# A change to a kernel

A Trainium2 kernel in raw Bass. Each change is traced through the code before it is run; then its result is given, and at the end why.

## The inputs

From the reference program:

~~~python
D_MODEL = 2048
BATCH = 1
SEQ = 256
DEPTH = 1
HEAD_DIM = 128
D_MIX = D_MODEL
N_MIX_HEADS = D_MIX // HEAD_DIM
N_GMLP_GROUPS = N_MIX_HEADS // 4
N_RET_HEADS = (N_MIX_HEADS - N_GMLP_GROUPS) // 2
N_MLA_HEADS = N_MIX_HEADS - N_GMLP_GROUPS - N_RET_HEADS
RET_WIDTH = N_RET_HEADS * HEAD_DIM
MLA_WIDTH = N_MLA_HEADS * HEAD_DIM
GMLP_WIDTH = N_GMLP_GROUPS * HEAD_DIM
Q_LORA_RANK = D_MODEL // 4
KV_LORA_RANK = 512
QK_NOPE_DIM = 128
QK_ROPE_DIM = 64
V_HEAD_DIM = HEAD_DIM
QK_HEAD_DIM = QK_NOPE_DIM + QK_ROPE_DIM
CHUNK = 128
BLOCK_Q = 128
D_FF = ((8 * D_MODEL // 3 + 255) // 256) * 256
ROPE_BASE = 10000.0
EPS = 1e-6
IN_SIZES = [RET_WIDTH, RET_WIDTH, RET_WIDTH, RET_WIDTH,
            Q_LORA_RANK, KV_LORA_RANK, QK_ROPE_DIM,
            GMLP_WIDTH, GMLP_WIDTH]
IN_SPLITS = [int(s) for s in np.cumsum(IN_SIZES)[:-1]]
D_IN = int(sum(IN_SIZES))
kernel_name = "hybrid_retention_mla_gmlp_swiglu"
_drawn_inputs = setup_inputs
def setup_inputs(seed: int = 0) -> dict:
    key = jax.random.key(seed)
    ks = jax.random.split(key, 20)
    f32 = jnp.float32
    def w(k, shape, fan_in):
        return jax.random.normal(k, shape, f32) * (fan_in ** -0.5)
    def gain(k, shape):
        return 1.0 + 0.02 * jax.random.normal(k, shape, f32)
    L = DEPTH
    tri = jnp.tril(jnp.ones((CHUNK, CHUNK), f32))
    w_s = jax.random.normal(ks[10], (L, N_GMLP_GROUPS, CHUNK, CHUNK), f32) * (CHUNK ** -0.5) * tri
    return {
        "x": jax.random.normal(ks[0], (BATCH, SEQ, D_MODEL), f32),
        "positions": jnp.broadcast_to(jnp.arange(SEQ, dtype=jnp.int32), (BATCH, SEQ)),
        "attn_norm": gain(ks[1], (L, D_MODEL)),
        "w_in": w(ks[2], (L, D_MODEL, D_IN), D_MODEL),
        "mla_q_norm": gain(ks[3], (L, Q_LORA_RANK)),
        "w_uq": w(ks[4], (L, Q_LORA_RANK, N_MLA_HEADS * QK_HEAD_DIM), Q_LORA_RANK),
        "mla_kv_norm": gain(ks[5], (L, KV_LORA_RANK)),
        "w_ukv": w(ks[6], (L, KV_LORA_RANK, N_MLA_HEADS * (QK_NOPE_DIM + V_HEAD_DIM)), KV_LORA_RANK),
        "gmlp_v_norm": gain(ks[7], (L, GMLP_WIDTH)),
        "gmlp_w_s": w_s,
        "gmlp_b_s": 1.0 + 0.02 * jax.random.normal(ks[11], (L, N_GMLP_GROUPS, CHUNK), f32),
        "mix_norm": gain(ks[12], (L, D_MIX)),
        "w_out": w(ks[13], (L, D_MIX, D_MODEL), D_MIX),
        "ffn_norm": gain(ks[14], (L, D_MODEL)),
        "w_gate": w(ks[15], (L, D_MODEL, D_FF), D_MODEL),
        "w_up": w(ks[16], (L, D_MODEL, D_FF), D_MODEL),
        "w_down": w(ks[17], (L, D_FF, D_MODEL), D_FF),
        "final_norm": gain(ks[18], (D_MODEL,)),
    }
def setup_inputs(seed=0):
    import zlib
    import numpy as np
    out = dict(_drawn_inputs(seed))
    spreads = {}
    factors = {'mla_q_norm': 6.444,
     'mla_kv_norm': 4.258,
     'gmlp_v_norm': 8.0,
     'gmlp_b_s': 8.0,
     'mix_norm': 4.099,
     'ffn_norm': 4.75,
     'final_norm': 2.828}
    for name, (base, spread) in spreads.items():
        noise = np.random.default_rng([zlib.crc32(name.encode()), seed]).standard_normal(out[name].shape)
        drawn = base * np.exp(spread * noise) if base else spread * noise
        out[name] = __import__('jax').numpy.asarray(drawn.astype(out[name].dtype))
    for name, factor in factors.items():
        out[name] = (out[name] * factor).astype(out[name].dtype)
    return out
~~~

## The kernel

This version passes the check below. Parts that the changes do not touch are left out, as marked.

~~~python
from contextlib import ExitStack
import numpy as np
import concourse.bass as bass
from concourse import mybir
F32 = mybir.dt.float32
F32R = mybir.dt.float32r
I32 = mybir.dt.int32
ACT = mybir.ActivationFunctionType
ALU = mybir.AluOpType
AX = mybir.AxisListType
P = 128
TOK = 2
D = 2048
KT = D // P
COLS = 512
KC = 4
RING = 4
AHEAD = 3
# ... lines 19 to 21 left out
D_FF = 5632
FS = D_FF // COLS
HKT = D_FF // P
# ... lines 25 to 31 left out
FF0 = 66
FB = KT // 2
DN0 = FF0 + FS * FB
# ... lines 35 to 40 stand in the diff
OUT_ORDER = [(0, 0), (1, 0), (0, 1), (1, 1), (0, 2), (1, 2), (0, 3), (1, 3)] + [
    (s, g) for s in (2, 3) for g in range(4)]
READERS = {"rt": "a", "rs": "v", "ro": "a", "cq": "av", "ck": "av", "pt": "a",
# ... lines 44 to 74 left out
    return sum(engine in READERS[u[0]] for u in ORDER[:n + 1])
def build(nc, t):
    with ExitStack() as ctx:
        base = (nc.sbuf_base + 31) // 32 * 32
        def at(name, offset, shape, dt=F32):
            return nc.alloc_sbuf_tensor_at(name, [P, *shape], dt, offset=base + offset)
        def sem(name):
            return ctx.enter_context(nc.semaphore(name))
        K = 1024
        raw = [at(f"raw{i}", 8 * K * i, [KC, COLS]) for i in range(RING)]
        w_lo = [at(f"w_lo{i}", 8 * K * i, [KC, COLS], F32R) for i in range(RING)]
        w_hi = [at(f"w_hi{i}", 32 * K + 8 * K * i, [KC, COLS], F32R) for i in range(RING)]
        t_sum = [at(f"t_sum{i}", 64 * K + 8 * K * i, [4, COLS]) for i in range(2)]
        t_lo = [at(f"t_lo{i}", 64 * K + 8 * K * i, [4, COLS], F32R) for i in range(2)]
        t_hi = [at(f"t_hi{i}", 80 * K + 8 * K * i, [4, COLS], F32R) for i in range(2)]
        xin = at("xin", 96 * K, [TOK, D])
# ... lines 91 to 94 left out
        for p in range(FB):
            blocks = [7, P] if p in SUMS else [2, 2 * P]
            size = 4 * blocks[0] * blocks[1]
            xp_hi.append(at(f"xp_hi{p}", offset, blocks, F32R))
            xp_lo.append(at(f"xp_lo{p}", offset + size, blocks, F32R))
            offset += 2 * size
        H0 = 153 * K
        assert offset <= H0
        hid = at("hid", H0, [HKT, 2 * P])
# ... lines 104 to 111 stand in the diff
        cqT_hi, cqT_lo = at("cqT_hi", H0 + 12 * K, [4, 2 * P], F32R), at("cqT_lo", H0 + 28 * K, [4, 2 * P], F32R)
        Z0 = 64 * K
        z_ret = at("z_ret", Z0, [TOK, 3072])
# ... lines 115 to 147 left out
        cos_r = at("cos_r", SG, [TOK, P])
        sin_r = at("sin_r", SG + 1 * K, [TOK, P])
        cos_m = at("cos_m", SG + 2 * K, [TOK, PE_W])
# ... lines 151 to 159 stand in the diff
        inv = at("inv", SM + 1280, [96])
        S = at("stats", SM + 1664, [192])
        pos_i = at("pos_i", SM + 2432, [TOK], I32)
        assert base + SM + 2464 <= nc.sbuf_usable_end
# ... lines 164 to 169 left out
        eps, pos_f = stat(1), stat(TOK)
        smax, nmax, psums, rinv = stat(2), stat(2), stat(2), stat(6)
        ss_x2, ss_x3 = stat(8), stat(8)
        class Norm:
            def __init__(self, name, n):
                self.ss, self.rms, self.r = stat(n), stat(n), stat(n)
                self.squared = sem(f"{name}_squared")
                self.summed = sem(f"{name}_summed")
                self.rooted = sem(f"{name}_rooted")
                self.ready = sem(f"{name}_rstd")
        nx, ncq, nck, nx2, nx3 = (Norm(n, TOK) for n in ("x", "cq", "ck", "x2", "x3"))
# ... lines 181 to 183 left out
        ps = ctx.enter_context(nc.psum_tensor("ps", [P, 8, 512], F32))
        bank = [ps[:, i, :] for i in range(8)]
# ... lines 186 to 188 left out
        raw_in = [sem(f"raw_in{i}") for i in range(4)]
        half_in = [sem("half_in0"), sem("half_in1")]
        half_hi, half_lo, warm_set = sem("half_hi"), sem("half_lo"), sem("warm_set")
        hi_ready, lo_ready = sem("hi_ready"), sem("lo_ready")
        chunk_used = sem("chunk_used")
        xT_in = [sem(f"xT_in{i}") for i in range(4)]
        x_in = [sem("x_in0"), sem("x_in1")]
        xT_hi_made, xT_made = sem("xT_hi_made"), sem("xT_made")
        gains_in, ident_in, consts_in, causal_in, pos_in = (
            sem(n) for n in ("gains_in", "ident_in", "consts_in", "causal_in", "pos_in"))
        ws_in, vgain_in, fnorm_in = sem("ws_in"), sem("vgain_in"), sem("fnorm_in")
        eps_set = sem("eps_set")
        unit_filled = sem("unit_filled")
        unit_act, unit_dve = sem("unit_act"), sem("unit_dve")
        acc_done, acc_free = sem("acc_done"), sem("acc_free")
        first_free = sem("first_free")
        xs_filled, xs_sum, xs_hi, xs_made = sem("xs_filled"), sem("xs_sum"), sem("xs_hi"), sem("xs_made")
        sum_step, tops_hi = sem("sum_step"), sem("tops_hi")
        mix_done, mix_first, mix_step = sem("mix_done"), sem("mix_first"), sem("mix_step")
# ... lines 208 to 215 stand in the diff
        pool_step, dve_step = sem("pool_step"), sem("dve_step")
        rotated, silu_g, ret_ready = sem("rotated"), sem("silu_g"), sem("ret_ready")
        cq_scaled, ck_scaled = sem("cq_scaled"), sem("ck_scaled")
        kpe_put, pe_rotated = sem("kpe_put"), sem("pe_rotated")
        masked, exped, inverted = sem("masked"), sem("exped"), sem("inverted")
        ws_masked, gv_ready, gm_sum = sem("ws_masked"), sem("gv_ready"), sem("gm_sum")
        mla_ready, gm_ready = sem("mla_ready"), sem("gm_ready")
        gained, scaled_act, scaled_dve = sem("gained"), sem("scaled_act"), sem("scaled_dve")
        table_set, out_done = sem("table_set"), sem("out_done")
        ACC_C, ACC_G, ACC_O = 10, 16, 20
        DONE_C, DONE_G, DONE_O = 6, 9, 11
        x_v = t["x"].rearrange("b (t p) c -> p (b t) c", p=P)
# ... lines 228 to 234 stand in the diff
                return C_W[(n - C0) // 4]
            return 384 if UQ0 <= n < UKV0 else COLS
        block = ctx.enter_context(nc.Block())
        @block.sync
        def _(sp):
            def load(n, slot, src):
                sp.wait_ge(chunk_used, n - (RING - 1))
                k, c = src.shape[1], src.shape[2]
                sp.dma_start(raw[slot][:, 0:k, 0:c], src).then_inc(raw_in[slot], 16)
            for n in range(4):
                sp.dma_start(xT_raw[:, 4 * n:4 * n + 4, :], xT_v[:, 4 * n:4 * n + 4, :]).then_inc(xT_in[n], 16)
                if n < 2:
                    sp.dma_start(raw[n][:, 0:2, :], w["w_in"][:, 4 * n:4 * n + 2, 0:COLS]).then_inc(half_in[n], 16)
                    sp.dma_start(raw[n][:, 2:4, :], w["w_in"][:, 4 * n + 2:4 * n + 4, 0:COLS]).then_inc(raw_in[n], 16)
                else:
                    sp.dma_start(raw[n][:], w["w_in"][:, 4 * n:4 * n + 4, 0:COLS]).then_inc(raw_in[n], 16)
            with sp.Fori(1, 6) as i:
                col = sp.snap(i * COLS)
# ... lines 253 to 260 left out
            for n in range(UKV0, G0):
                load(n, n % 4, w["w_ukv"][:, :, (n - UKV0) * 512:(n - UKV0 + 1) * 512])
            for n in range(G0, O0):
                s, p = divmod(n - G0, 4)
                c = (GV_BASE, GU_BASE)[s]
                load(n, n % 4, w["w_in"][:, 4 * p:4 * p + 4, c:c + COLS])
            for n in range(O0, FF0):
                s, g = OUT_ORDER[n - O0]
                load(n, n % 4, w["w_out"][:, 4 * g:4 * g + 4, s * COLS:(s + 1) * COLS])
            def load_rows(n, slot, src):
                sp.wait_ge(chunk_used, n - (RING - 1))
                sp.dma_start(raw[slot][:].rearrange("p a b -> p (a b)").unsqueeze(1), src).then_inc(raw_in[slot], 16)
            with sp.Fori(0, FS) as i:
                for p in range(FB):
# ... lines 275 to 281 stand in the diff
            sp.wait_ge(out_done, 16 * 2 * TOK)
        @block.gpsimd
        def _(pool):
# ... lines 285 to 295 left out
            parts, rest = [], 2.0 * np.pi
# ... lines 297 to 321 left out
        def _(act):
# ... lines 323 to 497 left out
            def prep_hi(i, q, parts="bt"):
                slot, p = (FF0 + q) % 4, q % FB
# ... lines 500 to 504 left out
                s, done = SUMS.index(p), SUMS.index(p) + NS * (q // FB)
# ... lines 506 to 512 left out
            for n in range(G0, FF0):
# ... lines 514 to 552 left out
                if n == G0 + 4:
                    act.wait_ge(acc_free, ACC_G + 2)
                    nc.scalar.activation(sq_g[:], z_gv[:], ACT.Square).then_inc(ngv.squared, 1)
                    root(ngv, 1, P)
                if n == G0 + 7:
                    act.wait_ge(unit_act, read_by("a", INDEX[("mo", MH - 1)]))
                    nc.scalar.activation(sq_mla, y_mla[:], ACT.Square).then_inc(nmla.squared, 1)
                if n == O0 + 1:
                    act.wait_ge(gm_sum, GH)
                    nc.scalar.activation(sq_g[:], z_gu[:], ACT.Square).then_inc(ngm.squared, 1)
                    root(ngm, 1, P)
                if n in x2_step:
                    s = x2_step[n]
                    for b in range(TOK):
                        act.wait_ge(acc_free, ACC_O + 2 * s + b + 1)
                        if s + b:
                            act.wait_ge(nx2.squared, 2 * s + b)
                        nc.scalar.activation(sq_g[:, 0, :], xin[:, b, s * COLS:(s + 1) * COLS], ACT.Square,
                                             accum_out=ss_x2[:, b * 4 + s:b * 4 + s + 1]).then_inc(nx2.squared, 1)
            def keep_hidden(i, banks):
                for u in range(2):
# ... lines 574 to 586 stand in the diff
                        for j, u in enumerate(UNITS[FF0]):
                            act.wait_ge(unit_filled, INDEX[u] + 1)
                            split_pair_hi(u, late_bank[j])
                        prep_hi(i, 2, "t")
                    elif p == 0:
                        keep_hidden(i, (3, 3))
                    if p == 4:
                        act.wait_ge(mix_done, i * 2 + 1)
                        if not first:
                            act.wait_ge(mixed, i * 2)
                        nc.scalar.activation(mix[:, 0, :], bank[4], ACT.Copy).then_inc(mix_first, 1)
                    if p == FB - 1:
                        if first:
                            act.wait_ge(nx2.ready, 1)
                        for b in range(TOK):
                            act.wait_ge(ffn_done, i * 3 + (2 * b + 1))
# ... lines 603 to 609 stand in the diff
                        root(nx2, 1, D)
            ffn(0, first=True)
# ... lines 612 to 640 stand in the diff
                act.dma_start(out_v[:, b, 0:ACT_OUT], cols).then_inc(out_done, 16)
        @block.vector
        def _(dve):
# ... lines 644 to 649 left out
            def low(n, k=KC, c=COLS):
                dve.wait_ge(hi_ready, n + 1)
                nc.vector.tensor_tensor(w_lo[n % 4][:, 0:k, 0:c], raw[n % 4][:, 0:k, 0:c],
                                        w_hi[n % 4][:, 0:k, 0:c].bitcast(F32), ALU.subtract).then_inc(lo_ready, 1)
            def low_at(i, body, n, k=KC):
                dve.wait_ge(hi_ready, i * body + (n + 1))
                nc.vector.tensor_tensor(w_lo[n % 4][:, 0:k, :], raw[n % 4][:, 0:k, :],
                                        w_hi[n % 4][:, 0:k, :].bitcast(F32), ALU.subtract).then_inc(lo_ready, 1)
# ... lines 658 to 806 left out
            def prep_lo(i, q, parts="sl"):
                n, slot, p = FF0 + q, (FF0 + q) % 4, q % FB
# ... lines 809 to 813 left out
                s, done = SUMS.index(p) % 2, SUMS.index(p) + NS * (q // FB)
                t1, t3, t2, t4 = (t_sum[s][:, j, :] for j in range(4))
                b12, b22, b21 = raw[slot][:, 0, :], raw[slot][:, 2, :], raw[slot][:, 3, :]
# ... lines 817 to 834 left out
            for n in range(G0, FF0):
                if n in out_step:
                    s = out_step[n]
                    dve.wait_ge(acc_done, DONE_O + s + 1)
                    for b in range(TOK):
                        if b:
                            dve.wait_ge(chunk_used, n + 1)
                        cols = xin[:, b, s * COLS:(s + 1) * COLS]
# ... lines 843 to 856 left out
                for u in UNITS.get(n, []):
# ... lines 858 to 871 left out
                    elif kind == "gs":
# ... lines 873 to 875 left out
                        for j in range(2):
                            g = 2 * h + j
                            cols = z_gu[:, :, g * P:(g + 1) * P]
# ... lines 879 to 896 left out
                if n == G0 + 6:
                    dve.wait_ge(vgain_in, 16)
                    nc.vector.tensor_tensor(z_gv[:], z_gv[:], vgain.unsqueeze(1).to_broadcast([P, TOK, COLS]),
                                            ALU.mult).then_inc(gv_ready, 1)
# ... lines 901 to 907 left out
            def mix_sums(i):
                u3_u4, v = mix[:, 1:3, :], mix[:, 3, :]
                dve.wait_ge(mix_first, i + 1)
                dve.wait_ge(mix_done, i * 2 + 2)
                nc.vector.tensor_tensor(v, mix[:, 0, :], bank[5], ALU.subtract).then_inc(mix_step, 1)
                dve.wait_ge(mix_step, i * 3 + 1)
                nc.vector.tensor_tensor(u3_u4, ps[:, 6:8, :], v.unsqueeze(1).to_broadcast([P, 2, COLS]),
# ... lines 915 to 937 stand in the diff
                        for j, u in enumerate(UNITS[FF0]):
                            dve.wait_ge(unit_filled, INDEX[u] + 1)
                            split_pair_lo(u, late_bank[j])
# ... lines 941 to 949 stand in the diff
                            if b == 0:
                                dve.wait_ge(ffn_done, i * 3 + 2)
                            else:
                                dve.wait_ge(chunk_used, i * FB + (FF0 + FB))
                            nc.vector.scalar_tensor_tensor(out=gate[:, b, :], in0=bank[2 + b],
# ... lines 955 to 961 stand in the diff
                        dve.wait_ge(nx2.squared, 8)
                        nc.vector.tensor_reduce(nx2.ss, ss_x2.rearrange("p (t s) -> p t s", t=TOK), AX.X,
                                                ALU.add).then_inc(nx2.summed, 1)
                        invert(nx2)
            ffn(0, first=True)
# ... lines 967 to 1003 stand in the diff
        def _(pe_):
            def product(out, hi, lo, w_h, w_l, start, stop):
                nc.tensor.matmul(out, hi, w_h, start=start, stop=False)
                nc.tensor.matmul(out, hi, w_l, start=False, stop=False)
                return nc.tensor.matmul(out, lo, w_h, start=False, stop=stop)
            def rows(n, b, src_hi, src_lo, kts, banks, start, stop, width=COLS, first=0):
                cols = slice(b * P, (b + 1) * P)
                for j, k in enumerate(kts):
                    mm = product(bank[banks + b][:, 0:width], src_hi[:, k, cols], src_lo[:, k, cols],
                                 w_hi[n % 4][:, first + j, 0:width], w_lo[n % 4][:, first + j, 0:width],
                                 start and j == 0, stop and j == len(kts) - 1)
                return mm
            def chunk(n, src_hi, src_lo, kts, banks, start, stop, width=COLS, free=None, i=0, body=0, done=None):
                pe_.wait_ge(lo_ready, i * body + (n + 1))
# ... lines 1018 to 1037 left out
            def turn_tiles(b, src, kt):
                for k in range(2):
                    for tb in range(TOK):
                        mm = turn(b[:, k * 256 + tb * P:k * 256 + (tb + 1) * P], src[:, tb, (kt + k) * P:(kt + k + 1) * P])
                return mm
# ... lines 1043 to 1152 left out
            for n in range(UQ0, G0):
# ... lines 1154 to 1166 left out
                for h in range(2):
                    cols = slice(h * head_w, h * head_w + P)
# ... lines 1169 to 1174 left out
                for b in range(TOK):
                    toks = slice(b * P, (b + 1) * P)
                    for k in range(4):
                        parts = [m[:, k, 0:2 * head_w].rearrange("p (h c) -> p h c", h=2)[:, :, off:off + rest] for m in (hi, lo)]
# ... lines 1179 to 1195 left out
            def group(out, x_hi, x_lo, w_h, w_l, start, stop, resumed=False):
                n = 3 * len(x_hi)
                for j in range(len(x_hi)):
                    for m, (x, wt) in enumerate(((x_hi[j], w_h[j]), (x_hi[j], w_l[j]), (x_lo[j], w_h[j]))):
                        mm = nc.tensor.matmul(out, x, wt, start=start and j + m == 0, stop=stop and 3 * j + m == n - 1,
                                              skip_group_check=resumed)
                return mm
            def hidden_turn(i, u):
                if u == 0:
                    pe_.wait_ge(hid_made, i * 2)
                else:
                    pe_.wait_ge(hid_kept, i * 2 - 1)
                turn_tiles(bank[3], gate, 2 * u).then_inc(turned, 1)
# ... lines 1209 to 1212 left out
            def sums_chunk(i, p, first, late=False):
                slot, s = (FF0 + p) % 4, SUMS.index(p)
                start, stop = s == 0, s == NS - 1
                bare = {"b11": 1, "b22": 2, "b21": 3}
                tops = {"t1": 0, "t3": 1, "t2": 2, "t4": 3}
# ... lines 1218 to 1227 left out
                for out, x, right in products[6:] if late else products[:6] if first and start else products:
# ... lines 1229 to 1239 left out
                    if right in bare:
                        j, hi, lo = bare[right], w_hi[slot], w_lo[slot]
                    else:
                        j, hi, lo = tops[right], t_hi[s % 2], t_lo[s % 2]
# ... lines 1244 to 1249 left out
            def plain_chunk(i, p, first):
                slot = (FF0 + p) % 4
                if first:
                    after(unit_dve, "v", ("xt2", p))
                sides = ((0, 0), (1, 0), (0, 1), (1, 1)) if p in (5, 6) else ((0, 0), (0, 1), (1, 0), (1, 1))
                for g, (b, up) in enumerate(sides):
# ... lines 1256 to 1262 left out
                    toks = slice(b * P, (b + 1) * P)
                    cols = (1, 3) if not up else (0, 2)
# ... lines 1265 to 1267 left out
                    if p == 5 and g == 1:
                        mm.then_inc(part_done, 1)
                    if p == FB - 1 and g < 3:
                        mm.then_inc(ffn_done, 1)
                mm.then_inc(chunk_used, 1)
            def ffn(i, first=False):
                for p in range(FB):
                    pe_.wait_ge(lo_ready, i * FB + (FF0 + p + 1))
# ... lines 1276 to 1278 left out
                        plain_chunk(i, p, first)
                    if p == 0 and not first:
                        hidden_turn(i, 0)
# ... lines 1282 to 1341 stand in the diff
    log_gamma = np.log1p(-np.exp2(-5.0 - np.arange(RH, dtype=np.float64)))
    rel = i[None, :] - i[:, None]
    near = np.where(rel >= 0, np.exp(log_gamma[:, None, None] * np.maximum(rel, 0.0)), 0.0)
    far = np.exp(log_gamma[:, None, None] * (rel + P))
    decay = np.concatenate([near, far], axis=2).transpose(1, 0, 2) * P ** -0.5
    return {
        "inv": np.broadcast_to(inv.astype(np.float32), (P, 96)).copy(),
        "ident": np.eye(P, dtype=np.float32),
        "decay": decay.astype(np.float32).copy(),
        "causal": np.where(i[None, :] <= i[:, None], 0.0, -1e30).astype(np.float32),
    }
# ... lines 1353 to 1359 stand in the diff
    from concourse.bass_utils import run_bass_kernel_spmd as _run
    nc = _bacc.Bacc("TRN2", target_bir_lowering=False, num_devices=1,
                    dynamic_dma_scratch_size=1024)
    arrays, t = {}, {}
    laid = {
# ... lines 1365 to 1370 stand in the diff
        a = np.ascontiguousarray(a)
        arrays[f"in_{name}"] = a
        t[name] = nc.dram_tensor(f"in_{name}", a.shape, mybir.dt.from_np(a.dtype), kind="ExternalInput").ap()
    t["out"] = nc.dram_tensor("out_0", (1, TOK * P, D), F32, kind="ExternalOutput").ap()
# ... lines 1375 to 1377 left out
~~~

## The check

Each version is built for the chip and then run in the instruction-level simulator with its race detector on. The run must end, and the outputs must be finite and agree with the reference within bounds. A version can fail by a data race, a semaphore race, a deadlock, NaN or inf, wrong values, a read of memory that it has not written, or a refusal by the build. The simulator fills memory that was never written with NaN and refuses most reads of bytes that still belong to an earlier tile.

## Change 1, to the kernel above

~~~diff
--- before.py
+++ after.py
@@ -35,6 +35,9 @@
 N_CHUNKS = DN0 + HKT
 SUMS = (0, 2, 4)
 NS = len(SUMS)
+DQ = HKT // 2
+DSUMS = (0, 4, 8, 12, 16)
+DNS = len(DSUMS)
 ACT_OUT = 768
 C_BASE, GU_BASE, GV_BASE = 3072, 4160, 4672
 C_W = [512, 288, 288]
@@ -104,8 +107,9 @@
         mix = at("mix", H0 + 44 * K, [4, COLS])
         gate = at("gate", H0 + 52 * K, [TOK, COLS])
         xf = at("xf", H0 + 56 * K, [8, P])
-        dx_hi = [at(f"dx_hi{i}", H0 + 56 * K + 2 * K * i, [2 * P], F32R) for i in range(RING)]
-        dx_lo = [at(f"dx_lo{i}", H0 + 57 * K + 2 * K * i, [2 * P], F32R) for i in range(RING)]
+        xo_hi = [at(f"xo_hi{i}", 112 * K + 8 * K * i, [8, P], F32R) for i in range(RING)]
+        xo_lo = [at(f"xo_lo{i}", 116 * K + 8 * K * i, [8, P], F32R) for i in range(RING)]
+        sf = at("sf", H0 + 64 * K, [4, P])
         yT_hi = at("yT_hi", H0, [KT, 2 * P], F32R)
         yT_lo = at("yT_lo", H0 + 16 * K, [KT, 2 * P], F32R)
         ckT_hi, ckT_lo = at("ckT_hi", H0 + 8 * K, [4, 2 * P], F32R), at("ckT_lo", H0 + 24 * K, [4, 2 * P], F32R)
@@ -151,9 +155,9 @@
         sin_m = at("sin_m", SG + 2 * K + 512, [TOK, PE_W])
         warm = at("warm", SG, [COLS], mybir.dt.bfloat16)
         sq_g = at("sq_g", SG, [TOK, COLS])
-        fnorm = at("fnorm", 112 * K, [D])
-        junk_f = at("junk_f", 120 * K, [TOK, 4, COLS])
-        SM = H0 + 64 * K
+        fnorm = at("fnorm", H0 + 56 * K, [D])
+        junk_f = at("junk_f", H0 + 52 * K, [TOK, COLS])
+        SM = H0 + 66 * K
         ident = at("ident", SM, [P])
         causal = at("causal", SM + 512, [P])
         gcols = at("gcols", SM + 1024, [G_ROWS])
@@ -208,8 +212,8 @@
         part_done, mixed = sem("part_done"), sem("mixed")
         ffn_done, gate_set, hid_made = sem("ffn_done"), sem("gate_set"), sem("hid_made")
         turned, hid_kept = sem("turned"), sem("hid_kept")
-        dx_split, dx_made = sem("dx_split"), sem("dx_made")
-        res_done, res_added = sem("res_done"), sem("res_added")
+        xo_split, xo_step, xo_made = sem("xo_split"), sem("xo_step"), sem("xo_made")
+        res_step = sem("res_step")
         down_done = sem("down_done")
         proj_done, proj_free = sem("proj_done"), sem("proj_free")
         angles, sines, trig = sem("angles"), sem("sines"), sem("trig")
@@ -228,7 +232,8 @@
         xT_v = t["xT"].rearrange("(k p) n -> p k n", p=P)
         out_v = t["out"].rearrange("b (t p) c -> p (b t) c", p=P)
         w = {n: t[n].rearrange("l (k p) n -> p (l k) n", p=P)
-             for n in ("w_in", "w_uq", "w_ukv", "w_out", "w_down")}
+             for n in ("w_in", "w_uq", "w_ukv", "w_out")}
+        w_dn = t["w_dn"].rearrange("(a p) c -> p a c", p=P)
         w_gu = t["w_gu"].rearrange("(a p) c -> p a c", p=P)
         def width(n):
             if C0 <= n < UQ0:
@@ -275,7 +280,7 @@
                     load_rows(i * FB + (FF0 + p), (FF0 + p) % 4, w_gu[:, bass.ds(i * FB + p, 1), :])
             with sp.Fori(0, HKT // 4) as i:
                 for p in range(4):
-                    load_rows(i * 4 + (DN0 + p), (DN0 + p) % 4, w["w_down"][:, bass.ds(i * 4 + p, 1), :])
+                    load_rows(i * 4 + (DN0 + p), (DN0 + p) % 4, w_dn[:, bass.ds(i * 4 + p, 1), :])
             for b in range(TOK):
                 sp.wait_ge(scaled_dve, b + 1)
                 sp.dma_start(out_v[:, b, ACT_OUT:D], xin[:, b, ACT_OUT:D]).then_inc(out_done, 16)
@@ -574,13 +579,22 @@
                     act.wait_ge(turned, i * 2 + (u - 1))
                     nc.scalar.activation(hid[:, bass.ds(i * 4 + (2 * u - 4), 2), :].rearrange("p a b -> p (a b)"),
                                          bank[banks[u]], ACT.Copy).then_inc(hid_kept, 1)
-            def down_hi(i, k):
-                n = DN0 + k
-                act.wait_ge(raw_in[n % 4], i * 16 + 16 * (n // 4 + 1))
-                nc.scalar.activation(w_hi[n % 4][:], raw[n % 4][:], ACT.Copy).then_inc(hi_ready, 1)
-                act.wait_ge(hid_kept, 2 * FS if k >= HKT - 4 else 2 * FS - 2)
-                nc.scalar.activation(dx_hi[k % 4][:], hid[:, bass.ds(i * 4 + k, 1), :].rearrange("p a b -> p (a b)"),
-                                     ACT.Copy).then_inc(dx_split, 1)
+            def down_sums_before(m):
+                return sum(d % DQ in DSUMS for d in range(m))
+            def down_hi(m):
+                n, q, slot = DN0 + m, m % DQ, (DN0 + m) % 4
+                act.wait_ge(raw_in[slot], 16 * (n // 4 + 1))
+                blocks = slice(1, 4) if q in DSUMS else slice(0, 4)
+                nc.scalar.activation(w_hi[slot][:, blocks, :], raw[slot][:, blocks, :], ACT.Copy).then_inc(hi_ready, 1)
+                act.wait_ge(hid_kept, 2 * FS if q >= DQ - 2 else 2 * FS - 2)
+                nc.scalar.activation(xo_hi[m % 4][:, 0:4, :].rearrange("p a b -> p (a b)"),
+                                     hid[:, 2 * q:2 * q + 2, :].rearrange("p a b -> p (a b)"), ACT.Copy).then_inc(xo_split, 1)
+                if q in DSUMS:
+                    s = down_sums_before(m)
+                    act.wait_ge(sum_step, 3 * (NS * FS + s + 1))
+                    nc.scalar.activation(t_hi[s % 2][:], t_sum[s % 2][:], ACT.Copy).then_inc(tops_hi, 1)
+                    act.wait_ge(xo_step, 3 * (s + 1))
+                    nc.scalar.activation(xo_hi[m % 4][:, 4:8, :], sf[:], ACT.Copy).then_inc(xo_split, 1)
             def ffn(i, first=False, last=False):
                 for p in range(FB):
                     if p == 0 and first:
@@ -603,7 +617,7 @@
                             nc.scalar.activation(gate[:, b, :], bank[b], ACT.Silu,
                                                  scale=nx2.r[:, b:b + 1]).then_inc(gate_set, 1)
                     if last and p + AHEAD >= FB:
-                        down_hi(0, p + AHEAD - FB)
+                        down_hi(p + AHEAD - FB)
                     else:
                         prep_hi(i, p + AHEAD)
                     if first and p == 0:
@@ -612,29 +626,44 @@
             with act.Fori(1, FS - 1) as i:
                 ffn(i)
             ffn(FS - 1, last=True)
-            for k in range(4):
-                if k == 0:
-                    keep_hidden(FS, (2, 3))
+            nc.scalar.activation(nx3.rms[:, 0:1], eps, ACT.Sqrt).then_inc(table_set, 1)
+            def square_bank(h, b, up):
+                done = 4 * h + 2 * b + up
+                if done == 3:
+                    act.wait_ge(chunk_used, DN0 + DQ)
+                else:
+                    act.wait_ge(down_done, done + (1 if h == 0 else 0))
+                if done >= 2:
+                    act.wait_ge(nx3.squared, done - 1)
+                c = 4 * b + 2 * h + up
+                nc.scalar.activation(junk_f[:, done % 2, :], bank[2 * up + b], ACT.Square,
+                                     accum_out=ss_x3[:, c:c + 1]).then_inc(nx3.squared, 1)
+            for m in range(2 * DQ):
+                h, q = divmod(m, DQ)
+                if m == 0:
+                    keep_hidden(FS, (3, 3))
                     act.wait_ge(chunk_used, DN0)
                     act.dma_start(fnorm[:], t["final_norm"].partition_broadcast(P)).then_inc(fnorm_in, 16)
-                down_hi(0, k + AHEAD)
-            with act.Fori(1, HKT // 4 - 1) as i:
-                for k in range(4):
-                    down_hi(i, k + AHEAD)
-            down_hi(0, HKT - 1)
-            nc.scalar.activation(nx3.rms[:, 0:1], eps, ACT.Sqrt).then_inc(table_set, 1)
+                if q == DSUMS[-1]:
+                    act.wait_ge(mix_done, 2 * (FS + h) + 1)
+                    act.wait_ge(mixed, 2 * (FS + h))
+                    nc.scalar.activation(mix[:, 0, :], bank[4], ACT.Copy).then_inc(mix_first, 1)
+                if m == DQ - 1:
+                    for b in range(TOK):
+                        for up in range(2):
+                            square_bank(0, b, up)
+                if m + AHEAD < 2 * DQ:
+                    down_hi(m + AHEAD)
             for b in range(TOK):
-                for c in range(4):
-                    act.wait_ge(down_done, 4 * b + c + 1)
-                    nc.scalar.activation(junk_f[:, b, c, :], bank[4 - 4 * b + c], ACT.Square,
-                                         accum_out=ss_x3[:, 4 * b + c:4 * b + c + 1]).then_inc(nx3.squared, 1)
+                for up in range(2):
+                    square_bank(1, b, up)
                 act.wait_ge(nx3.summed, b + 1)
                 if b == 0:
                     act.wait_ge(table_set, 2)
                 nc.scalar.activation(nx3.rms[:, b:b + 1], nx3.ss[:, b:b + 1], ACT.Sqrt, bias=eps,
                                      scale=1.0 / D).then_inc(nx3.rooted, 1)
                 act.wait_ge(nx3.ready, b + 1)
-                act.wait_ge(gained, 4 * b + 4)
+                act.wait_ge(gained, 4 + 2 * b + 2)
                 cols = xin[:, b, 0:ACT_OUT]
                 nc.scalar.activation(cols, cols, ACT.Copy, scale=nx3.r[:, b:b + 1]).then_inc(scaled_act, 1)
                 act.wait_ge(scaled_act, b + 1)
@@ -915,23 +944,60 @@
                                         ALU.add).then_inc(mix_step, 1)
                 dve.wait_ge(mix_step, i * 3 + 2)
                 nc.vector.tensor_tensor(v, bank[7], mix[:, 1, :], ALU.add).then_inc(mix_step, 1)
-            def mix_banks(i, half):
+            def mix_banks(i, half, used):
                 if half == 0:
                     dve.wait_ge(part_done, i + 1)
                 else:
-                    dve.wait_ge(chunk_used, i * FB + (FF0 + 6))
+                    dve.wait_ge(chunk_used, used)
                     dve.wait_ge(mix_step, i * 3 + 3)
                 banks = ps[:, 2 * half:2 * half + 2, :]
                 nc.vector.tensor_tensor(banks, banks, mix[:, 2 * half:2 * half + 2, :],
                                         ALU.subtract if half else ALU.add).then_inc(mixed, 1)
-            def down_lo(i, k):
-                n = DN0 + k
-                dve.wait_ge(hi_ready, i * 4 + (n + 1))
-                nc.vector.tensor_tensor(w_lo[n % 4][:], raw[n % 4][:], w_hi[n % 4][:].bitcast(F32),
+            def down_sums_before(m):
+                return sum(d % DQ in DSUMS for d in range(m))
+            def down_lo(m):
+                n, q, slot = DN0 + m, m % DQ, (DN0 + m) % 4
+                x = hid[:, 2 * q:2 * q + 2, :].rearrange("p a (t c) -> p (a t) c", t=TOK)
+                if q not in DSUMS:
+                    dve.wait_ge(hi_ready, n + 1)
+                    nc.vector.tensor_tensor(w_lo[slot][:], raw[slot][:], w_hi[slot][:].bitcast(F32),
+                                            ALU.subtract).then_inc(lo_ready, 1)
+                    dve.wait_ge(xo_split, m + down_sums_before(m) + 1)
+                    nc.vector.tensor_tensor(xo_lo[m % 4][:, 0:4, :], x, xo_hi[m % 4][:, 0:4, :].bitcast(F32),
+                                            ALU.subtract).then_inc(xo_made, 1)
+                    return
+                s = down_sums_before(m)
+                t1, t3, t2, t4 = (t_sum[s % 2][:, j, :] for j in range(4))
+                b12, b22, b21 = raw[slot][:, 0, :], raw[slot][:, 2, :], raw[slot][:, 3, :]
+                before = 3 * (NS * FS + s)
+                dve.wait_ge(raw_in[slot], 16 * (n // 4 + 1))
+                nc.vector.tensor_tensor(t_sum[s % 2][:, 0:2, :], raw[slot][:, 1:3, :],
+                                        b12.unsqueeze(1).to_broadcast([P, 2, COLS]), ALU.add).then_inc(sum_step, 1)
+                dve.wait_ge(sum_step, before + 1)
+                nc.vector.tensor_tensor(t2, t1, b22, ALU.add).then_inc(sum_step, 1)
+                dve.wait_ge(sum_step, before + 2)
+                nc.vector.tensor_tensor(t4, t2, b21, ALU.add).then_inc(sum_step, 1)
+                s3_s1, n2, s4 = sf[:, 0:2, :], sf[:, 2, :], sf[:, 3, :]
+                dve.wait_ge(xo_split, m + s + 1)
+                if s:
+                    dve.wait_ge(xo_made, DSUMS[(s - 1) % DNS] + DQ * ((s - 1) // DNS) + 1)
+                nc.vector.tensor_tensor(s3_s1, x[:, 0:4:3, :], x[:, 1:2, :].to_broadcast([P, 2, P]),
+                                        ALU.subtract).then_inc(xo_step, 1)
+                dve.wait_ge(xo_step, 3 * s + 1)
+                nc.vector.tensor_tensor(n2, sf[:, 1, :], x[:, 0, :], ALU.add).then_inc(xo_step, 1)
+                dve.wait_ge(xo_step, 3 * s + 2)
+                nc.vector.tensor_tensor(s4, x[:, 2, :], n2, ALU.subtract).then_inc(xo_step, 1)
+                dve.wait_ge(sum_step, before + 3)
+                dve.wait_ge(hi_ready, n + 1)
+                nc.vector.tensor_tensor(w_lo[slot][:, 1:4, :], raw[slot][:, 1:4, :], w_hi[slot][:, 1:4, :].bitcast(F32),
+                                        ALU.subtract)
+                nc.vector.tensor_tensor(xo_lo[m % 4][:, 0:4, :], x, xo_hi[m % 4][:, 0:4, :].bitcast(F32), ALU.subtract)
+                dve.wait_ge(tops_hi, NS * FS + s + 1)
+                nc.vector.tensor_tensor(t_lo[s % 2][:], t_sum[s % 2][:], t_hi[s % 2][:].bitcast(F32),
                                         ALU.subtract).then_inc(lo_ready, 1)
-                dve.wait_ge(dx_split, i * 4 + (k + 1))
-                nc.vector.tensor_tensor(dx_lo[k % 4][:], hid[:, bass.ds(i * 4 + k, 1), :].rearrange("p a b -> p (a b)"),
-                                        dx_hi[k % 4][:].bitcast(F32), ALU.subtract).then_inc(dx_made, 1)
+                dve.wait_ge(xo_split, m + s + 2)
+                nc.vector.tensor_tensor(xo_lo[m % 4][:, 4:8, :], sf[:], xo_hi[m % 4][:, 4:8, :].bitcast(F32),
+                                        ALU.subtract).then_inc(xo_made, 1)
             def ffn(i, first=False, last=False):
                 for p in range(FB):
                     if p == 0 and first:
@@ -941,9 +1007,9 @@
                         prep_lo(i, 2, "l")
                     if p == 4:
                         mix_sums(i)
-                        mix_banks(i, 0)
+                        mix_banks(i, 0, None)
                     if p == 5:
-                        mix_banks(i, 1)
+                        mix_banks(i, 1, i * FB + (FF0 + 6))
                     if p == FB - 1:
                         for b in range(TOK):
                             dve.wait_ge(gate_set, i * 2 + (b + 1))
@@ -955,7 +1021,7 @@
                                                            scalar=nx2.r[:, b:b + 1], in1=gate[:, b, :],
                                                            op0=ALU.mult, op1=ALU.mult).then_inc(hid_made, 1)
                     if last and p + AHEAD >= FB:
-                        down_lo(0, p + AHEAD - FB)
+                        down_lo(p + AHEAD - FB)
                     else:
                         prep_lo(i, p + AHEAD)
                     if first and p == 0:
@@ -967,37 +1033,46 @@
             with dve.Fori(1, FS - 1) as i:
                 ffn(i)
             ffn(FS - 1, last=True)
-            def add_residual(b):
-                for c in range(4):
-                    if b + c < 4:
-                        dve.wait_ge(res_done, 4 * b + c + 1)
-                    else:
-                        dve.wait_ge(chunk_used, DN0 + 4)
-                    out = bank[4 - 4 * b + c]
-                    nc.vector.tensor_tensor(out, out, xin[:, b, c * COLS:(c + 1) * COLS], ALU.add).then_inc(res_added, 1)
-            down_lo(0, AHEAD)
-            for k in range(1, 4):
-                if k < 3:
-                    add_residual(k - 1)
-                down_lo(0, k + AHEAD)
-            with dve.Fori(1, HKT // 4 - 1) as i:
-                for k in range(4):
-                    down_lo(i, k + AHEAD)
-            down_lo(0, HKT - 1)
-            dve.wait_ge(fnorm_in, 16)
-            dve.wait_ge(res_added, 8)
+            def residual(h, half):
+                i, col = FS + h, 1024 * h + COLS * half
+                if half == 0:
+                    dve.wait_ge(mix_step, 3 * i + 3)
+                parts = mix[:, 2 * half:2 * half + 2, :]
+                nc.vector.tensor_tensor(parts, parts, xin[:, :, col:col + COLS],
+                                        ALU.subtract if half else ALU.add).then_inc(res_step, 1)
+                dve.wait_ge(res_step, 2 * h + half + 1)
+            def gain_bank(h, b, up):
+                col = 1024 * h + COLS * up
+                nc.vector.tensor_tensor(xin[:, b, col:col + COLS], bank[2 * up + b], fnorm[:, col:col + COLS],
+                                        ALU.mult).then_inc(gained, 1)
+            for m in range(2 * DQ):
+                h, q = divmod(m, DQ)
+                if q == DSUMS[-1]:
+                    mix_sums(FS + h)
+                    residual(h, 0)
+                    mix_banks(FS + h, 0, None)
+                    residual(h, 1)
+                if q == DSUMS[-1] + 1:
+                    mix_banks(FS + h, 1, DN0 + m + 1)
+                if m == DQ - 1:
+                    dve.wait_ge(fnorm_in, 16)
+                    for b in range(TOK):
+                        for up in range(2):
+                            dve.wait_ge(nx3.squared, 2 * b + up + 1)
+                            gain_bank(0, b, up)
+                if m + AHEAD < 2 * DQ:
+                    down_lo(m + AHEAD)
             for b in range(TOK):
-                for c in range(4):
-                    dve.wait_ge(nx3.squared, 4 * b + c + 1)
-                    if c == 3:
+                for up in range(2):
+                    dve.wait_ge(nx3.squared, 4 + 2 * b + up + 1)
+                    if up:
                         nc.vector.tensor_reduce(nx3.ss[:, b:b + 1], ss_x3[:, 4 * b:4 * b + 4], AX.X,
                                                 ALU.add).then_inc(nx3.summed, 1)
-                    cols = slice(c * COLS, (c + 1) * COLS)
-                    nc.vector.tensor_tensor(xin[:, b, cols], bank[4 - 4 * b + c], fnorm[:, cols], ALU.mult).then_inc(gained, 1)
+                    gain_bank(1, b, up)
                 dve.wait_ge(nx3.rooted, b + 1)
                 nc.vector.reciprocal(nx3.r[:, b:b + 1], nx3.rms[:, b:b + 1]).then_inc(nx3.ready, 1)
                 dve.wait_ge(nx3.ready, b + 1)
-                dve.wait_ge(gained, 4 * b + 4)
+                dve.wait_ge(gained, 4 + 2 * b + 2)
                 cols = xin[:, b, ACT_OUT:D]
                 nc.vector.tensor_scalar(cols, cols, nx3.r[:, b:b + 1], None, ALU.mult).then_inc(scaled_dve, 1)
         @block.tensor
@@ -1282,60 +1357,90 @@
             ffn(0, first=True)
             with pe_.Fori(1, FS) as i:
                 ffn(i)
-            def down_group(k, b, c, start=False, stop=False, resumed=True):
-                slot, toks = (DN0 + k) % 4, slice(b * P, (b + 1) * P)
-                return group(bank[4 - 4 * b + c], [dx_hi[k % 4][:, toks]], [dx_lo[k % 4][:, toks]],
-                             [w_hi[slot][:, c, :]], [w_lo[slot][:, c, :]], start, stop, resumed)
-            def down_ready(i, k):
-                pe_.wait_ge(lo_ready, i * 4 + (DN0 + k + 1))
-                pe_.wait_ge(dx_made, i * 4 + (k + 1))
-            pe_.wait_ge(mix_step, 3 * FS)
-            for k in range(2):
-                down_ready(0, k)
-                for c in range(4):
-                    down_group(k, 0, c, start=k == 0, resumed=False)
-                if k == 0:
-                    pe_.wait_ge(hid_made, 2 * FS)
-                    for u in range(2):
-                        turn_tiles(bank[2 + u], gate, 2 * u).then_inc(turned, 1)
-                for c in range(4):
-                    if k == 0 and c >= 2:
-                        pe_.wait_ge(hid_kept, 2 * FS - 3 + c)
-                    mm = down_group(k, 1, c, start=k == 0, resumed=False)
+            def down_sums_before(m):
+                return sum(d % DQ in DSUMS for d in range(m))
+            def down_ready(m):
+                pe_.wait_ge(lo_ready, DN0 + m + 1)
+                pe_.wait_ge(xo_made, m + 1)
+            def down_sums(m):
+                h, q = divmod(m, DQ)
+                slot, s, x_hi, x_lo = (DN0 + m) % 4, down_sums_before(m), xo_hi[m % 4], xo_lo[m % 4]
+                start, stop = q == 0, q == DSUMS[-1]
+                bare = {"b11": 1, "b22": 2, "b21": 3}
+                tops = {"t1": 0, "t3": 1, "t2": 2, "t4": 3}
+                down_ready(m)
+                if start:
+                    pe_.wait_ge(mix_step, 3 * (FS + h))
+                for out, x, right in ((4, 0, "b11"), (5, 6, "t2"), (7, 5, "t1"), (6, 4, "t3"),
+                                      (0, 2, "b21"), (2, 7, "b22"), (1, 3, "t4")):
+                    if start and out < 3:
+                        if h:
+                            pe_.wait_ge(gained, {0: 1, 2: 2, 1: 3}[out])
+                        elif out == 2:
+                            pe_.wait_ge(hid_made, 2 * FS - 1)
+                        else:
+                            pe_.wait_ge(gate_set, 2 * FS - (1 if out == 0 else 0))
+                    if right in bare:
+                        j, hi, lo = bare[right], w_hi[slot], w_lo[slot]
+                    else:
+                        j, hi, lo = tops[right], t_hi[s % 2], t_lo[s % 2]
+                    mm = group(bank[out], [x_hi[:, x, :]], [x_lo[:, x, :]], [hi[:, j, :]], [lo[:, j, :]],
+                               start, stop and out >= 4)
+                    if stop and out in (4, 6):
+                        mm.then_inc(mix_done, 1)
                 mm.then_inc(chunk_used, 1)
-            for k in range(2, 4):
-                down_ready(0, k)
-                for b in range(TOK):
-                    for c in range(4):
-                        if k == 3 and b == 0:
-                            pe_.wait_ge(res_added, c + 1)
-                        mm = down_group(k, b, c, stop=k == b + 2, resumed=k > b + 2)
-                        if k == b + 2 and b + c < 4:
-                            mm.then_inc(res_done, 1)
-                mm.then_inc(chunk_used, 1)
-            with pe_.Fori(1, HKT // 4 - 1) as i:
-                for k in range(4):
-                    down_ready(i, k)
-                    for b in range(TOK):
-                        for c in range(4):
-                            if k == 0 and b == 1:
-                                pe_.wait_ge(res_added, 4 + c + 1)
-                            mm = down_group(k, b, c)
-                    mm.then_inc(chunk_used, 1)
-            early = range(HKT - 4, HKT - 1)
-            for k in early:
-                down_ready(0, k)
-                for c in range(4):
-                    down_group(k, 0, c)
-            for k in early:
-                down_group(k, 1, 0)
-            down_ready(0, HKT - 1)
-            for c in range(4):
-                down_group(HKT - 1, 0, c, stop=True).then_inc(down_done, 1)
-            for c in range(4):
-                for k in early if c else ():
-                    down_group(k, 1, c)
-                down_group(HKT - 1, 1, c, stop=True).then_inc(down_done, 1)
+            def down_plain(m, sides, stop=False):
+                q, slot, x_hi, x_lo = m % DQ, (DN0 + m) % 4, xo_hi[m % 4], xo_lo[m % 4]
+                for b, up in sides:
+                    cols = (1, 3) if not up else (0, 2)
+                    mm = group(bank[2 * up + b], [x_hi[:, 2 * j + b, :] for j in range(2)],
+                               [x_lo[:, 2 * j + b, :] for j in range(2)], [w_hi[slot][:, j, :] for j in cols],
+                               [w_lo[slot][:, j, :] for j in cols], q == 1 and b + up == 2,
+                               stop or q == DSUMS[-1] + 1, resumed=q > DSUMS[-1] + 1)
+                return mm
+            by_half, by_token = ((0, 0), (1, 0), (0, 1), (1, 1)), ((0, 0), (0, 1), (1, 0), (1, 1))
+            for m in range(2 * DQ - 3):
+                h, q = divmod(m, DQ)
+                if q in DSUMS:
+                    down_sums(m)
+                    if m == 0:
+                        hidden_turn(FS, 0)
+                    continue
+                down_ready(m)
+                if q == 1:
+                    down_plain(m, by_token[:1])
+                    if h == 0:
+                        hidden_turn(FS, 1)
+                    down_plain(m, by_token[1:3])
+                    if h == 0:
+                        pe_.wait_ge(hid_kept, 2 * FS)
+                    else:
+                        pe_.wait_ge(gained, 4)
+                    down_plain(m, by_token[3:]).then_inc(chunk_used, 1)
+                elif q == DSUMS[-1] + 1:
+                    down_plain(m, by_half[:2]).then_inc(part_done, 1)
+                    down_plain(m, by_half[2:]).then_inc(chunk_used, 1)
+                elif q == DSUMS[-1] + 2:
+                    pe_.wait_ge(mixed, 2 * (FS + h) + 1)
+                    down_plain(m, by_half[:2])
+                    pe_.wait_ge(mixed, 2 * (FS + h) + 2)
+                    down_plain(m, by_half[2:]).then_inc(chunk_used, 1)
+                elif q == DQ - 1:
+                    for side in by_token[:3]:
+                        down_plain(m, (side,), stop=True).then_inc(down_done, 1)
+                    down_plain(m, by_token[3:], stop=True).then_inc(chunk_used, 1)
+                else:
+                    down_plain(m, by_token).then_inc(chunk_used, 1)
+            last = range(2 * DQ - 3, 2 * DQ)
+            for m in last[:2]:
+                down_ready(m)
+                down_plain(m, by_token[:3])
+            down_ready(last[2])
+            for side in by_token[:3]:
+                down_plain(last[2], (side,), stop=True).then_inc(down_done, 1)
+            for m in last[:2]:
+                down_plain(m, by_token[3:])
+            down_plain(last[2], by_token[3:], stop=True).then_inc(down_done, 1)
 def consts():
     inv = np.concatenate([1.0 / 10000.0 ** (np.arange(0, d, 2, dtype=np.float64) / d) for d in (P, PE_W)])
     i = np.arange(P, dtype=np.float64)
@@ -1353,7 +1458,10 @@
 def gate_up_blocks(gate, up):
     halves = [np.asarray(m)[0].reshape(FB, 2, P, FS, COLS) for m in (up, gate)]
     return np.stack(halves, 4).transpose(3, 0, 2, 1, 4, 5).reshape(FS * FB * P, 4 * COLS)
-_INS = ["x", "positions", "w_in", "w_uq", "w_ukv", "gmlp_v_norm", "w_out", "w_down", "final_norm"]
+def half_blocks(w):
+    v = np.asarray(w)[0].reshape(DQ, 2, P, 2, 2, COLS)
+    return v[..., ::-1, :].transpose(3, 0, 2, 1, 4, 5).reshape(2 * DQ * P, 4 * COLS)
+_INS = ["x", "positions", "w_in", "w_uq", "w_ukv", "gmlp_v_norm", "w_out", "final_norm"]
 _GAINS = ["attn_norm", "mla_q_norm", "mla_kv_norm", "mix_norm", "ffn_norm", "gmlp_b_s"]
 def kernel(**inputs):
     import concourse.bacc as _bacc
@@ -1365,6 +1473,7 @@
         "xT": np.asarray(inputs["x"]).reshape(TOK * P, D).T,
         "gains": np.concatenate([np.asarray(inputs[n]).reshape(-1, P) for n in _GAINS]).T,
         "w_sT": np.asarray(inputs["gmlp_w_s"])[0].transpose(2, 0, 1),
+        "w_dn": half_blocks(inputs["w_down"]),
         "w_gu": gate_up_blocks(inputs["w_gate"], inputs["w_up"]),
     }
     for name, a in [(n, inputs[n]) for n in _INS] + list(laid.items()) + list(consts().items()):
~~~

### Trace

1. Hunks in order.
- DQ=22, DSUMS=(0,4,8,12,16), DNS=5.
- dx_hi/dx_lo become xo_hi/xo_lo at 112K–144K; new sf at H0+64K (2K).
- fnorm moves to H0+56K, junk_f to H0+52K (4K), SM up 2K.
- Semaphores xo_split, xo_step, xo_made, res_step replace dx_*, res_*.
- w_down becomes host-reordered w_dn, 44 rows of 4x512.
- ACT: down_hi, square_bank and an unrolled loop of 44.
- DVE: mix_banks gains `used`; down_lo, residual, gain_bank.
- PE: down_sums, down_plain and a new tail.
- Host: half_blocks and the input list.

2. Space. SM = 219K = 224256; plus 2464 gives 226720. Active SBUF is 229376, less the declared 1024 of scratch 228352. The exact base and usable end are not printed; nothing printed shows the assert firing. hid ends H0+44K, mix 52K, gate 56K, fnorm 64K, sf 66K, where SM begins. SG's definition is left out.

3. Do xo buffers clobber live xp? The xp sizes are 3x7K + 5x4K = 41K, exactly 112K to H0 if they start after xin, with xp0 to 119K, xp1 to 123K, xp2 to 130K, xp3 to 134K, xp4 to 141K and xp5 to 145K. xo[0] (112–120K) is written at p=5 of the last ffn. down_hi(0) waits for raw_in of chunk 154, whose load waited `chunk_used, n - (RING - 1)` = 151: chunks 0..150, and 150 is p=4. So xp0..xp4 are finished. m=1 needs p=5 done, m=2 p=6, m=3 p=7. Closed by that load wait. The same rule gives reuse: m+4 loads only after chunk m.

4. t_sum/t_hi/t_lo reuse: s=0 takes buffer 0, last used by p=4, finished as above; s=1 (m=4) takes buffer 1, last used by p=2; s=5 (m=22) takes buffer 1 after s=3 (m=12). All behind raw_in. sum_step base is 3*33=99 and tops_hi base 33, matching 3 sums in each of 11 blocks.

5. xo_split counts: each m gives one, each sum one more. For m=4, s=1: five from m=0..3 (sum at 0), the sixth is the first part, and `m + s + 1` = 6. The second part is 7 = m+s+2. Plain m=5: 5+2+1 = 8, right. sf rewriting: count 6 follows ACT's previous read of sf, and `xo_made, DSUMS[(s-1)%5]+...+1` covers DVE's read. For s=5 it waits 17, after m=16. ACT publishes hi_ready and the first xo_split before waiting on sum_step and xo_step, so there is no cycle with DVE. In sums chunks the w_lo and first xo_lo writes carry no increment, but later DVE instructions do; the Trainium skill calls the VectorE queue strict FIFO, with the next op not starting until the pipe empties when held, so could PE read early? The t_lo and second xo_lo ops follow, with increments, and each waits for ACT work. PE waits both lo_ready and xo_made, and xo_made is posted two or more DVE ops after the earlier writes. This is the least explicit order in the change.

6. Algebra. x0=A11, x1=A21, x2=A12, x3=A22 (row token, column k tile). sf = (A11-A21, A22-A21, n2=A22-A21+A11, A12-n2). half_blocks reverses the column half: raw = (B12,B11,B22,B21). t1=B11+B12, t3=B22+B12, t2=B11+B12+B22, t4=t2+B21.
v = A11B11 - n2·t2. mix1 = v + (A11-A21)t3 = A21B11 - A22·t2; bank1 = A22·t4 + mix1 = A21B11+A22B21, right. mix2 = v + (A22-A21)t1; bank2 - mix2 = A11B12 + A12B22, right. mix3 = mix1+bank7 = -A21B12-A22B22; bank3 minus it is right. bank0 = A12B21 + A11B11. Residual: +x into mix0,1 (added), mix2,3 - x (subtracted), both giving +x; columns 1024h+512·up agree with the host layout.

7. Starting banks at m=0. Bank 0 waits gate_set 21, bank 2 hid_made 21, bank 1 gate_set 22, banks 4–7 mix_step 33. Bank 3 takes hidden_turn(11,0) after `hid_made, 22`; ACT keeps it at `turned` 21; turn 1 waits hid_kept 21; plain side (1,1) waits hid_kept 22 and starts there (`b + up == 2`). turned reached 20 in blocks 1..10, so 21 and 22 are right. down_hi reads tiles 0..39 after hid_kept 20 and tiles 40..43 (q=20,21) after 22.

8. Mixing. m=16: PE posts mix_done 23 after bank 4, and 24 after bank 6, banks 5 and 7 in between. ACT copies bank 4, then DVE reads 5,6,7. Then `chunk_used, DN0 + m + 1` guards banks 2,3, and PE at q=18 waits mixed 23 then 24. Accumulation resumes with start=False; the bits stay set, as the Trainium skill says VectorE writes do not change them. For h=1 (m=38) all are two higher, and mix[0] waits `mixed` 24. Is anything starved? down_lo(17) is issued at m=14 and down_lo(18) at m=15, before these waits.

9. Half boundary. m=21: down_done 1,2,3 after banks 0,2,1; the fourth uses chunk_used 176. ACT squares, DVE waits nx3.squared and gains in order bank 0,2,1,3. PE at m=22 waits gained 1, 2 and 3 for banks 0,2,1, and gained 4 at m=23 for bank 3. PE needs down_lo(22), issued at m=19, so no deadlock. junk_f lies on gate, last read by the turn in m=1; squares begin at m=21. Slot reuse waits squared done-1. fnorm's DMA waits chunk_used 154, after all ffn chunks.

10. Tail. m ends at 40; 41..43 post no chunk_used, and the last load needs 194 while m=40 brings 195. down_done goes 3 to 7; square_bank(1) waits 4,5,6,7. Statistics columns 4b+2h+up fill four per token before the reduce at squared 6 and 8. Final scaling waits gained 6 and 8. Output totals are unchanged.

11. Shapes: x[:,0:4:3] is [P,2,128] against a broadcast of x1; xin slices match mix; GpSimd and DMA touch no PSUM. w_down leaves both the dictionary and _INS. All legal on the printed lines.

12. The riskiest new access is xo over xp in the last ffn, closed by the load's `chunk_used` wait of step 3. What remains is the unprinted base and SG. The forecast is a pass.

Verdict before the run: it passes the check (chance of passing: 85 in 100).

### Result

The version passed the check. It also gave the right result on a Trainium2 chip.

## Why change 1 passed

A near version failed with a data race:

~~~text
RaceCondition: Single-core race (core 0)
WRITE(sf_99) without proper synchronization with prior op READ(xp_hi6_83) which is PE instruction #4017, but this WRITE is only synchronized with PE instructions through #4003.
Prior Instruction I-4875 :  PE Matmult out=[dt.float32@ps_set+1024:[[4096, 128], [1, 512]]] in=[dt.float32r@w_lo0_53_set:[[2048, 128], [1, 512]], dt.float32r@xp_hi6_83_set:[[512, 128], [1, 128]]] start_tensor_calc=False stop_tensor_calc=False tile_size=(128, 128) tile_position=(0, 0) 
[cut]
~~~

From that version to this one:

~~~diff
--- before.py
+++ after.py
@@ -110,5 +110,5 @@
         xo_hi = [at(f"xo_hi{i}", 112 * K + 8 * K * i, [8, P], F32R) for i in range(RING)]
         xo_lo = [at(f"xo_lo{i}", 116 * K + 8 * K * i, [8, P], F32R) for i in range(RING)]
-        sf = at("sf", 144 * K, [4, P])
+        sf = at("sf", H0 + 64 * K, [4, P])
         yT_hi = at("yT_hi", H0, [KT, 2 * P], F32R)
         yT_lo = at("yT_lo", H0 + 16 * K, [KT, 2 * P], F32R)
@@ -158,5 +158,5 @@
         fnorm = at("fnorm", H0 + 56 * K, [D])
         junk_f = at("junk_f", H0 + 52 * K, [TOK, COLS])
-        SM = H0 + 64 * K
+        SM = H0 + 66 * K
         ident = at("ident", SM, [P])
         causal = at("causal", SM + 512, [P])
~~~

The place most easily broken is the first write of `sf`. It comes in `down_lo(0)`, called at p=5 of the last FFN block. The `raw_in` wait of chunk 154, whose load waited for `chunk_used` 151, covers chunks up to p=4. Its strongest tie to PE's progress is `mix_banks(i, 1, i * FB + (FF0 + 6))`, called just before it, which waits for `chunk_used` 152, so only chunks up to p=5 are known finished. Any storage it shares with the operands of p=6 or 7 is unprotected.

This version avoids that by address: `sf = at("sf", H0 + 64 * K, [4, P])` begins where `fnorm` ends and fills exactly the 2K opened by `SM = H0 + 66 * K`.

The near version put `sf` at 144K to 146K. If the xp tiles start at 112K (that line is left out), `xp_hi6` fills 145K to 147K and is read at p=6, needing `chunk_used` 153. The message names this pair: the `sf` write is synchronized through PE instruction #4003, while the `xp_hi6` read is #4017. The code supplies the rule: a buffer laid on another needs a wait that covers its last reader on another engine. The xo tiles do reuse that region, and each is covered: xo[0], xo[1], xo[2] and xo[3] wait for p=4, p=5, p=6 and p=7, and lie only on tiles finished by then.

The trace in hindsight. The forecast was right. One detail is false: step 8 says that all counts are two higher for h=1, but `part_done` is one higher (13) and the `chunk_used` count is 22 higher; the code's formulas give these values, so the verdict does not change. Step 3 decided it, by reducing reuse to the load's `chunk_used` count; step 2 covers `sf` itself only by listing it after `fnorm` and before SM, without asking what that address avoids. The start of the xp tiles in step 3 and the base and scratch limit in step 2 rest on left-out lines or an assumption; the build passing settles the space doubt. The simulator pass settles the unincremented `w_lo` and `xo_lo` writes of step 5 for its own race rules only; the correct chip result is one favourable observation.

To carry over. When a change lays new buffers over old operands near a phase boundary, compute each one's byte range and compare the highest chunk its first write waits for with the last chunk that reads those bytes. Do this for small scratch tiles too.
